# Two-layer trunk: recurrent mixer, windowed attention with sinks, and two MLPs

A Trainium2 kernel in Tile, and a series of changes to it. Each change is traced through the code, then its result is given.

Activations and weights are split into a high part and a remainder, and each projection product is three matmuls that accumulate in PSUM. In attention, step j of `STEPS` takes one head pair and one block of 128 queries: `stage_a` forms scores and exponentials, `stage_b` transposes them into a `pt` tile, and `stage_c` multiplies by the values. A generator supplies projection matmuls that `take` places between those stages, first for queries and keys and then for the `wo1` projection. Tags `A` (33 slots) and `W` (12 slots) hold most SBUF tiles, and tags `P`, `S`, `T`, `O` and `N` share the eight PSUM banks. The framework derives the semaphores from each tile's reads and writes and frees a slot after the tile's last read or write.

## The inputs

The reference program's inputs, by name, type and shape:

~~~text
x_prompt: float32 [1, 1024, 1024]
x_sample: float32 [8, 1, 1024]
state_rglru_h: float32 [1, 8, 1024]
state_rglru_conv: float32 [1, 8, 3, 1024]
cache_swa_k: float32 [1, 8, 128, 4, 64]
cache_swa_v: float32 [1, 8, 128, 4, 64]
norm_mix_g: float32 [2, 1024]
norm_mlp_g: float32 [2, 1024]
lru_w_in: float32 [1, 1024, 2048]
lru_conv_w: float32 [1, 4, 1024]
lru_conv_b: float32 [1, 1024]
lru_w_a: float32 [1, 4, 256, 256]
lru_b_a: float32 [1, 1024]
lru_w_x: float32 [1, 4, 256, 256]
lru_b_x: float32 [1, 1024]
lru_lambda: float32 [1, 1024]
lru_w_out: float32 [1, 1024, 1024]
attn_w_qkv: float32 [1, 1024, 1536]
attn_q_norm: float32 [1, 64]
attn_k_norm: float32 [1, 64]
attn_sinks: float32 [1, 16]
attn_w_out: float32 [1, 1024, 1024]
mlp_w_up: float32 [2, 1024, 4096]
mlp_w_down: float32 [2, 4096, 1024]
~~~

## The kernel

This version passes the check below. Parts that the changes do not touch are left out, as marked.

~~~python
import math
from contextlib import ExitStack
import numpy as np
import concourse.bass as bass
import concourse.tile as tile
from concourse import mybir
from concourse._compat import with_exitstack
F32 = mybir.dt.float32
F32R = mybir.dt.float32r
AF = mybir.ActivationFunctionType
ALU = mybir.AluOpType
PSUM = bass.MemoryType.PSUM
P = 128
D = 1024
M8 = D // P
SEQ = 1024
NS = 8
T = SEQ + NS
CH = T // 3
NCH = 3
DFF = 4096
NB = SEQ // P
HALF = T // 2
NCK = 5
NSP = [14, 15]
CHUNKS = [[range(3 * c, min(3 * c + 3, 14)) for c in range(NCK)],
          [[14, 0, 1]] + [range(3 * c - 1, 3 * c + 2) for c in range(1, NCK)]]
KEPT = [None, 14]
RQ = 2 * P * 3
QT = T // 4
KCOLS = [slice(c * CH, (c + 1) * CH) for c in range(NCH)]
QCOLS = [slice(0, 3 * P), slice(3 * P, 6 * P), slice(6 * P, T)]
NPAIR = DFF // (2 * P)
EPS = 1e-6
MASKED = 256.0 * 1e30
SLOPES = [2.0 ** (-8.0 * (h + 1) / 16.0) for h in range(16)]
HEAD_PERM = [((2 * (t // 4) + u) * 4 + t % 4) for t in range(8) for u in range(2)]
VEC = {}
# ... lines 39 to 47 left out
NVEC = _off
C_DIST, C_ID, C_BLK = 0, 256, 384
NCONST = 512
LRU = [(s[0], int(s[1])) for s in (
    "c1 c0 x4 g0 c2 c3 r0 c4 x5 s0 g1 c5 r1 x7 x6 s1 g2 r2 s2 c7 o5 c6 o0 o1 o3 g3 r3 s3 o6 o2 o4 o7").split()]
@with_exitstack
def trunk(ctx: ExitStack, tc: tile.TileContext, I, O):
    nc = tc.nc
    pe, act, dve, pool, sp = nc.tensor, nc.scalar, nc.vector, nc.gpsimd, nc.sync
    cp = ctx.enter_context(tc.tile_pool(name="cp", bufs=1))
    ap = ctx.enter_context(tc.tile_pool(name="ap", bufs=33))
    wp = ctx.enter_context(tc.tile_pool(name="wp", bufs=12))
    rp = ctx.enter_context(tc.tile_pool(name="rp", bufs=2))
# ... lines 61 to 65 left out
    def swap_banks(name):
        open_banks.close()
        psum["pool"] = open_banks.enter_context(tc.tile_pool(name=name, bufs=8, space=PSUM, reuse_waits="tile"))
    swap_banks("p0")
    def swap_small(name, bufs, width=CH):
        open_small.close()
        small["kind"] = name[0]
        small["width"] = width
        small["pool"] = open_small.enter_context(tc.tile_pool(name=name, bufs=bufs, reuse_waits="tile"))
    swap_small("s0", 9)
    cnt = [0]
    def nm(s):
        cnt[0] += 1
        return f"{s}{cnt[0]}"
    def A(s="a"):
        return ap.tile([P, T], F32, tag="A", name=nm(s))
    def W(s="w"):
        return wp.tile([P, T], F32, tag="W", name=nm(s))
    def S(s="s", n=CH):
        t = small["pool"].tile([P, small["width"]], F32, tag="S", name=nm(s))
        return t if n == small["width"] else t[:, :n]
    BANKS = {"N": 1, "P": 3, "S": 2, "T": 1, "O": 1}
    ring = ["P", "P", "P", "S", "S", "T", "O"]
    turn = [0]
    def B(tag=None):
        if tag is None:
            tag = ring[turn[0] % len(ring)]
            turn[0] += 1
        return psum["pool"].tile([P, 512], F32, tag=tag, bufs=BANKS[tag], name=nm("b" + tag))
    def DB(tag):
        return psum["pool"].tile([P, 1024], F32, tag="D" + tag, bufs=2 if tag == "G" else 1, name=nm("bD"))
    def quarters(x):
        return x.rearrange("p (b c) -> p b c", b=2)
    def inner(d):
        return quarters(d)[:, :, 0:QT]
    def r_(x):
        return x.bitcast(F32R)
    def cs(c):
        return c if isinstance(c, slice) else slice(c * CH, (c + 1) * CH)
    con = cp.tile([P, NCONST], F32, name="con")
    ones = cp.tile([P, P], F32, name="ones")
    pool.memset(ones, 1.0 / D)
    vec = cp.tile([P, NVEC], F32, name="vec")
    aux = cp.tile([P, CH], F32, name="aux")
    act.dma_start(vec, I["vec"])
    ident = con[:, C_ID:C_ID + P]
    blk = con[:, C_BLK:C_BLK + P]
    distM = con[:, C_DIST:C_DIST + 256]
    def V(n, m=0):
        o, _ = VEC[n]
        return vec[:, o + m:o + m + 1]
    def VV(n):
        o, w = VEC[n]
        return vec[:, o:o + w]
    eps = V("eps")
    raws = []
    def fetch(n):
        while len(raws) < min(n, len(units)):
            name, j, src, _ = units[len(raws)]
            direct = name[:2] != "dn" or j < 2
            if not direct and small["kind"] != "q":
                break
            if not direct:
                raws.append(small["pool"].tile([P, RQ], F32, tag="Q", name=nm("raw")))
            elif name[:2] == "ds" and j >= 2:
                raws.append(A("raw"))
            else:
                raws.append(rp.tile([P, D], F32, tag="R", name=nm("raw")))
            with ExitStack() as s:
                if name[:2] == "ds":
                    s.enter_context(tc.issue_after(last[("ds" if j else "dn") + name[2:]]))
                if name in ("k", "q") and j == 0:
                    s.enter_context(tc.issue_after(last["ds0"]))
                ins = sp.dma_start(raws[-1][:, 0:src.shape[1]], src).ins
                if j == 34 or name[:2] == "ds":
                    last[name] = ins
    def split_unit(raw, alloc, eng, parts=1):
        hi, lo = alloc("wh"), alloc("wl")
        for q in range(parts):
            sl = slice(q * D // parts, (q + 1) * D // parts)
            act.copy(r_(hi[:, sl]), raw[:, sl])
            eng.tensor_tensor(r_(lo[:, sl]), raw[:, sl], hi[:, sl], ALU.subtract)
        return hi, lo
    units = []
    loaded = {}
    def add_units(name, src, n, alloc=lambda j: W):
        for j in range(n):
            units.append((name, j, src[j], alloc(j)))
    for o in [("x", m) for m in range(4)] + LRU:
        if o[0] == "g":
            units.append(("gate", o[1], I["w_gate"][o[1]], W))
        elif o[0] in "xo":
            m = o[1] + (8 if o[0] == "x" else 0)
            units.append(("in", m, I["w_in"][m], W))
    add_units("wo0", I["w_out0"], 8, lambda j: W if j < 6 else A)
    for layer in range(2):
        add_units(f"up{layer}", I["w_up"][layer], 2 * NPAIR, lambda j: None)
        for b in range(4 * NCK):
            for j in range(2):
                units.append((f"dn{layer}", 2 * b + j, I[f"w_dn{layer}"][2 * b + j][:, 0:2 * P * len(CHUNKS[layer][b // 4])], None))
        add_units(f"ds{layer}", I[f"w_dn{layer}"][8 * NCK:], 2 * (NPAIR - NSP[layer]), lambda j: W)
        if layer == 0:
            for n, t in (("k", 0), ("q", 0), ("v", 0), ("v", 1), ("q", 1), ("q", 2), ("q", 3), ("k", 1),
                         ("q", 4), ("q", 5), ("q", 6), ("q", 7)):
                units.append((n, t, I["w_qkv"][{"q": 0, "k": 8, "v": 10}[n] + t], W))
            add_units("wo1", I["w_out1"], 8, lambda j: A if j in (2, 3) else W)
    index = {(n, j): k for k, (n, j, _, _) in enumerate(units)}
    nloaded = [0]
    def ensure(k):
        while nloaded[0] <= min(k, len(units) - 1):
            n, j, _, alloc = units[nloaded[0]]
            fetch(nloaded[0] + (4 if n[:2] == "dn" else 2))
            if alloc is None:
                loaded[(n, j)] = raws[nloaded[0]]
            else:
                loaded[(n, j)] = split_unit(raws[nloaded[0]], alloc, dve, 2 if nloaded[0] < 4 else 1)
            nloaded[0] += 1
    def unit(n, j, ahead=2):
        k = index[(n, j)]
        for _ in range(ahead):
            if k + 1 < len(units) and units[k + 1][3] is not None:
                k += 1
        ensure(k)
        return loaded.pop((n, j))
    def passes(w, x):
        (wh, wl), (xh, xl) = w, x
        return ((wh, xh), (wh, xl), (wl, xh))
    def mm_steps(outs, w, xs, chunks, col=lambda k: k * P, ks=None):
        nk = len(xs)
        for k in ks or range(nk):
            for a, (wt, xt) in enumerate(passes(w if isinstance(w, tuple) else w[k], xs[k])):
                for o, c in zip(outs, chunks):
                    last["mm"] = pe.matmul(o, lhsT=r_(wt[:, col(k):col(k) + P]), rhs=r_(xt[:, cs(c)]),
                                           start=(k == 0 and a == 0), stop=(k == nk - 1 and a == 2)).ins
            yield
    def run(steps):
        for _ in steps:
            pass
    def mm_group(*args, **kw):
        run(mm_steps(*args, **kw))
    def banks3(tag=None):
        return [B(tag)[:, :CH] for _ in range(NCH)]
    def proj(w, xs, **kw):
        for c in range(NCH):
            o = B()[:, :CH]
            mm_group([o], w, xs, [c], **kw)
            yield c, o
    last = {}
    def proj_many(ws, xs, evac, cols):
        for c in range(NCH):
            for i, w in enumerate(ws):
                sl = cols[i][c]
                o = B()[:, :sl.stop - sl.start]
                mm_group([o], w, xs, [sl])
                evac(i, c, o)
    def split_act_dve(hi, lo, src, sl, eng=dve):
        act.copy(r_(hi[:, sl]), src)
        eng.tensor_tensor(r_(lo[:, sl]), src, hi[:, sl], ALU.subtract)
    def block_sums(ps, s, w):
        hi, lo = S("shi"), S("slo")
        act.copy(r_(hi), s)
        dve.tensor_tensor(r_(lo), s, hi, ALU.subtract)
        pe.matmul(ps, lhsT=r_(w), rhs=r_(hi), start=True, stop=False)
        pe.matmul(ps, lhsT=r_(w), rhs=r_(lo), start=False, stop=True)
    class SumSq:
        def __init__(self, eng=dve):
            self.eng = eng
            self.last = None
            self.parts = []
        def add(self, x, m):
            s = S("sq")
            sq = act.activation(s, x, AF.Square).ins
            if m in (0, M8 - 1) or (m == M8 // 2 and self.eng is not dve):
                self.parts.append(s)
            else:
                eng = self.eng if m < M8 // 2 else dve
                self.last = eng.tensor_tensor(self.parts[-1], self.parts[-1], s, ALU.add).ins
            return sq, self.last
        def total(self, ps):
            s = self.parts[0]
            for x in self.parts[1:]:
                dve.tensor_tensor(s, s, x, ALU.add)
            block_sums(ps, s, ones)
    def rstd_m2(ps, out=None):
        r0, q = S("r0"), S("q")
        act.activation(q, ps, AF.Ln, bias=eps)
        act.activation(r0, q, AF.Exp, scale=-0.5)
        last["rstd"] = act.activation(q, r0, AF.Square).ins
        dve.scalar_tensor_tensor(q, ps, eps, q, ALU.add, ALU.mult)
        out = r0 if out is None else out
        dve.scalar_tensor_tensor(out, q, -3.0, r0, ALU.add, ALU.mult)
        return out
    def token_factors(ssq, out=None):
        ps = B("N")[:, :CH]
        with tc.high_priority():
            ssq.total(ps)
            return rstd_m2(ps, out)
    def norm_chunk(ssq, xs, gname, hs, c, engs=(dve, dve)):
        r = token_factors(ssq)
        for m in range(M8):
            t = S("t")
            dve.scalar_tensor_tensor(t, xs[m][:, cs(c)], V(gname, m), r, ALU.mult, ALU.mult)
            split_act_dve(hs[m][0], hs[m][1], t, cs(c), engs[m % 2])
    def pin_tables():
        tc.keep_in_program_order(act.preload_act_table_set("natural_log_exp_and_others"))
    def down_steps(w, srcs, xs, gname, hs, before=None, after=None, col=lambda m, k: k * P, early=0):
        for c in range(NCH):
            ssq = SumSq() if gname else None
            held = []
            if c == 0 and early:
                held = banks3("P")
                for m in range(3):
                    before(m, -1)
                    yield from mm_steps([held[m]], w(m), srcs, [c], col=lambda k: col(m, k), ks=range(early))
            for m in range(M8):
                if before:
                    before(m, c)
                o, ks = (held[m], range(early, M8)) if m < len(held) else (B("P" if held and m == 3 else None)[:, :CH], None)
                yield from mm_steps([o], w(m), srcs, [c], col=lambda k: col(m, k), ks=ks)
                dve.tensor_tensor(xs[m][:, cs(c)], o, xs[m][:, cs(c)], ALU.add)
                if after:
                    after(m, c)
                if gname:
                    with tc.high_priority():
                        ssq.add(xs[m][:, cs(c)], m)
            if gname:
                norm_chunk(ssq, xs, gname, hs, c)
    def entry_steps(w, srcs, xs, gname, r, spill, before, after, early=0):
        stats = []
        for c in range(NCH):
            ssq = SumSq()
            held = []
            if c == 0 and early:
                held = banks3("P")
                for m in range(3):
                    before(m, -1)
                    yield from mm_steps([held[m]], w(m), srcs, [c], ks=range(early))
            for m in range(M8):
                if m == 4 and stats:
                    factors(stats.pop(), B("N"))
                before(m, c)
                o, ks = (held[m], range(early, M8)) if m < len(held) else (B("P" if held and m == 3 else None)[:, :CH], None)
                yield from mm_steps([o], w(m), srcs, [c], ks=ks)
                x, y = xs[m][:, cs(c)], S("y")
                dve.tensor_tensor(y, o, x, ALU.add)
                act.dma_start(spill[m][:, cs(c)], y)
                ssq.add(y, m)
                act.activation(x, y, AF.Copy, scale=V(gname, m))
                if c == NCH - 1:
                    after(m)
            stats.append((ssq, r[:, cs(c)]))
        rs["late"] = stats.pop()
    def factors(stat, ps):
        ssq, out = stat
        ssq.total(ps[:, :CH])
        rstd_m2(ps[:, :CH], out)
    def out_proj(name, srcs, xsrc, gname, r, spill, **kw):
        xs, ws = [], []
        def need(n):
            while len(ws) < n:
                m = len(ws)
                ws.append(unit(name, m, 0))
                xs.append(A("x"))
                sp.dma_start(xs[m], xsrc[m])
        rs["tok"] = xs
        return xs, need, entry_steps(lambda m: ws[m], srcs, xs, gname, r, spill, **kw)
    H0, H1 = slice(0, HALF), slice(HALF, T)
    def op_of(src, alloc, n):
        t = alloc("op")
        act.copy(r_(t[:, 0:n]), src)
        dve.tensor_tensor(r_(t[:, n:2 * n]), src, t[:, 0:n], ALU.subtract)
        return t[:, 0:n], t[:, n:2 * n]
    def op_at(hi, lo):
        act.copy(r_(hi), lo)
        dve.tensor_tensor(r_(lo), lo, hi, ALU.subtract)
        return hi, lo
    class TokenOps:
        def __init__(self, xs):
            self.pairs = [(xs[2 * j], xs[2 * j + 1]) for j in range(4)]
            self.ops = {n: [] for n in ("B11", "B21", "T3", "T2", "T1", "T4", "B22")}
        def make(self, name, js=range(4)):
            for j in js:
                self.ops[name].append(getattr(self, name)(*self.pairs[j], j))
        def early(self, m):
            j = m // 2
            if m < 4:
# ... lines 352 to 359 left out
        def B11(self, e, o, j):
            return op_of(e[:, H0], A, HALF)
        def B21(self, e, o, j):
            return op_of(o[:, H0], A, HALF)
        def B22(self, e, o, j):
            return op_of(o[:, H1], A, HALF)
        def T3(self, e, o, j):
            return op_of(e[:, H1], A, HALF)
        def T2(self, e, o, j):
            dve.tensor_tensor(e[:, H1], o[:, H1], e[:, H0], ALU.subtract)
            return op_of(e[:, H1], A, HALF)
        def T1(self, e, o, j):
            return op_of(e[:, H0], A if j else W, HALF)
        def T4(self, e, o, j):
            dve.tensor_tensor(o[:, H0], o[:, H0], e[:, H1], ALU.subtract)
            return op_of(o[:, H0], A, HALF)
    BY = {1: ("A11", "B11"), 2: ("A12", "B21"), 3: ("S4", "B22"), 4: ("A22", "T4"),
          5: ("S1", "T1"), 6: ("S2", "T2"), 7: ("S3", "T3")}
    LOOK = 4
    ORDER = (1, 2, 6, 7, 5, 4, 3)
    FINAL = (1, 2, 6, 7, 5, 3, 4)
    LASTS = (("up", NPAIR - 1), ("dn", 4 * NCK - 1))
    SOON = (8, 9, 10, 11, 12, 13, 15)
    PROG = [("up", q, i) for q in (0, 1) for i in (1, 2)] + [("up", q, i) for i in (3, 7, 6, 5, 4) for q in (0, 1)]
    PROG += [("up", q, i) for q in range(2, NPAIR) for i in (FINAL if ("up", q) in LASTS else ORDER)]
    NUP = len(PROG)
    PROG += [("dn", b, i) for b in range(4 * NCK) for i in (FINAL if ("dn", b) in LASTS else ORDER)]
    SUMS = {"S1": ("A21", "A22", ALU.add), "S2": ("S1", "A11", ALU.subtract),
            "S3": ("A11", "A21", ALU.subtract), "S4": ("A12", "S2", ALU.subtract)}
    class PairWeights:
# ... lines 390 to 418 left out
        def build(self, upto):
            while self.n < min(upto, len(self.builds)):
# ... lines 421 to 426 left out
                self.n += 1
        def take(self, n):
            kind, q, i = PROG[n]
            k = (kind, q), BY[i][0]
            self.build(self.builds.index(k) + 1)
            return self.ops.pop(k)
        def look(self, n):
            kind, q, i = PROG[n]
            if n < 2 * len(ORDER):
                upto = self.builds.index(((kind, q), BY[i][0])) + 1 + LOOK
            else:
                upto = self.builds.index(((kind, q), "A11")) + SOON[ORDER.index(i)]
            self.build(upto)
# ... lines 440 to 449 left out
    def ahead_of_up(tok, pw, m):
        if 1 <= m <= 3:
            pw.build((0, 2, 7, 11)[m])
        tok.early(m)
    def load(src, n):
        t = A("tl")
        pool.dma_start(t[:, n:2 * n], src)
        return t[:, 0:n], t[:, n:2 * n]
    PLACE = {n: slice(k * HALF, (k + 1) * HALF) for k, n in enumerate(("B11", "T3", "B21", "B22", "T1", "T2", "T4"))}
    class Ahead:
        def __init__(self, layer):
            self.sums = hsum[layer]
            self.chunks = CHUNKS[layer]
            self.left = {c: [(BY[i][1], p) for i in ORDER for p in ks if p != KEPT[layer]] for c, ks in enumerate(self.chunks)}
            self.count = {c: len(x) for c, x in self.left.items()}
            self.ops = {c: {n: [] for n in PLACE} for c in range(NCK)}
            self.raw = []
        def fetch(self, c, upto, step):
            done = self.count[c] - len(self.left[c])
            for _ in range(max(0, min(upto - done, len(self.left[c])))):
                name, p = self.left[c].pop(0)
                self.raw.append((step, c, name, load(self.sums[p][:, PLACE[name]], HALF)))
        def split(self, step):
            with tc.issue_after(last["copy"]):
                while self.raw and self.raw[0][0] <= step - 4:
                    _, c, name, t = self.raw.pop(0)
                    self.ops[c][name].append(op_at(*t))
    def sums_of(e, o, to):
        t = small["pool"].tile([P, T], F32, tag="U", name=nm("ts"))
        def put(k, x):
            act.dma_start(to[:, k * HALF:k * HALF + x.shape[1]], x)
# ... lines 481 to 491 left out
    def sums_kept(e, o, ops):
        t = small["pool"].tile([P, T], F32, tag="U", name=nm("ts"))
        def put(name, src):
            ops[name].append(op_of(src, A, HALF))
# ... lines 496 to 510 left out
    xd = []
    def mlp_products(layer, tok, pw, r, spill, acc, gnext, after):
        ahead = Ahead(layer)
        nsp, rest = NSP[layer], 2 * (NPAIR - NSP[layer])
# ... lines 515 to 518 left out
        def last_tile(k):
            lo, hi = A("hdl"), A("hdh")
            pool.dma_start(lo, hid[layer][k])
            return hi, lo
# ... lines 523 to 606 left out
    def attention(hs):
        qg = cp.tile([P, 1], F32, name="qg")
        kg = cp.tile([P, 1], F32, name="kg")
        nsink = cp.tile([P, 16], F32, name="nsink")
        nsink_row = cp.tile([P, 1], F32, name="nsink_row")
# ... lines 612 to 619 left out
        den = [cp.tile([P, 4], F32, name=f"den{i}") for i in range(4)]
        fac = [cp.tile([P, 6 * NB], F32, name=f"fac{i}") for i in range(3)]
        halves = blk[:, 0:P:P // 2]
        def take_out(o):
            s, x = S("sq"), S("x")
            act.activation(s, o, AF.Square)
            act.copy(x, o)
            return s, x
        def qk_norm(sx, gcol):
            s, x = sx
            st = B("N")[:, :CH]
            pe.matmul(st, lhsT=blk, rhs=s, start=True, stop=True)
            r = rstd_m2(st)
            dve.scalar_tensor_tensor(x, x, gcol, r, ALU.mult, ALU.mult)
            return x
# ... lines 635 to 637 left out
        def parts(x):
            hi = S("hi")
            act.copy(r_(hi), x)
            dve.tensor_tensor(r_(x), x, hi, ALU.subtract)
            return hi, x
        def factors_of(y, x, st, q):
            act.activation(q, st, AF.Ln, bias=eps)
            act.activation(y, q, AF.Exp, scale=-0.5)
            act.activation(q, y, AF.Square)
            dve.scalar_tensor_tensor(q, st, eps, q, ALU.add, ALU.mult)
            dve.scalar_tensor_tensor(y, q, -3.0, y, ALU.add, ALU.mult)
            dve.scalar_tensor_tensor(x, st, eps, y, ALU.add, ALU.mult)
# ... lines 650 to 667 left out
        stq = {}
        def q_stats(t, c, s, part=False):
            if c == 0 or part:
                stq[t] = B("N")
# ... lines 672 to 678 left out
        def q_evac(t, c, ps):
            q_stats(t, c, q_take(t, c, ps), True)
        def k_evac(p, c, sx):
# ... lines 682 to 684 left out
            if c == 2:
# ... lines 686 to 689 left out
                pool.tensor_copy(ks[:, p, :], k[:, SEQ - o:T - o])
            for n, x in enumerate(parts(k)):
                for u, own in enumerate((lower, upper)):
                    for half in (lower, upper):
                        sp.dma_start(kst[p][u][n][half, cs(c)], x[own, :])
        done = {("q", 0), ("k", 0)}
        def proj_steps(tag, w, cols, take, evac):
            ps = [B("P")[:, :sl.stop - sl.start] for sl in cols]
            for k in range(M8):
                for a, (wt, xt) in enumerate(passes(w, hs[k])):
                    for c, sl in enumerate(cols):
                        pe.matmul(ps[c], lhsT=r_(wt[:, k * P:k * P + P]), rhs=r_(xt[:, sl]),
                                  start=(k == 0 and a == 0), stop=(k == M8 - 1 and a == 2))
                    yield
            sx = [take(c, o) for c, o in enumerate(ps)]
            yield
            for c in range(NCH):
                evac(c, sx[c])
                yield
            done.add(tag)
        v_tiles = [(W("vh"), W("vl")) for _ in range(2)]
        vnew = tc.dram_tile([2, D], F32, name="vnew")
        def vblk(b, p):
            h = b // 4
            o = (b % 4) * 256 + p * P
            return [x[:, o:o + P] for x in v_tiles[h]]
        def v_proj():
            w = [unit("v", 0, 1), unit("v", 1, 1)]
            def mms(o, sl):
                n = 0
                for k in range(M8):
                    wh, wl = w[k // 4]
                    xh, xl = hs[k]
                    ws = slice((k % 4) * 256, (k % 4) * 256 + 256)
                    for xt, wt in ((xh, wh), (xh, wl), (xl, wh)):
                        pe.matmul(o, lhsT=r_(xt[:, sl]), rhs=r_(wt[:, ws]), start=(n == 0), stop=(n == 3 * M8 - 1))
                        n += 1
            for b2 in range(NB // 2):
                ps = B("S")
                for j in range(2):
# ... lines 730 to 735 left out
                if b2 == 3:
                    vo = S("vo")
                    act.copy(vo[:, :256], ps[:, 256:512])
                    sp.dma_start(O["v"], vo[:, :256])
            ps = B("T")
            mms(ps[:NS, :256], slice(SEQ, T))
            vo = S("vo")
            act.copy(vo[:NS, :256], ps[:NS, :256])
            sp.dma_start(vnew.rearrange("h (n j) -> (h n) j", n=4), vo[:NS, :256])
        bias2 = A("bias")
        ses = [W("se"), W("se")]
        ses = [x[:, h * 514:h * 514 + 514].rearrange("p (u k) -> p u k", u=2) for x in ses for h in range(2)]
        outs = {}
        ohl = {}
        STEPS = [(t, b) for t in range(6) for b in range(NB)]
        STEPS += [(t, b) for t, lo, up in ((6, 0, 4), (7, 0, 4), (6, 4, 8), (7, 4, 8)) for b in range(lo, up)]
        J7 = STEPS.index((7, 3)) + 2
        osm = aux[:, 2 * P:2 * P + 8 * NS].rearrange("p (t n) -> p t n", t=8)
        live = {}
        def heads(t):
            p, i = divmod(t, 4)
            return [(2 * p + u) * 4 + i for u in range(2)]
        def stage_a(j):
            t, b = STEPS[j]
            p, i = divmod(t, 4)
            se, dn, s = ses[j % 4], den[j % 4], B("S")
            hd = heads(t)
            k0 = max(b - 1, 0) * P
            n = P if b == 0 else 2 * P
            f = fac[t % 3]
            for u in range(2):
                o = (j % 2) * 512 + u * 256
                pool.tensor_scalar(bias2[:, o + 256 - n:o + 256], distM[:, 256 - n:256], f[:, 2 * NB + 2 * b + u:2 * NB + 2 * b + u + 1],
                                   0.25 * SLOPES[hd[u]], ALU.mult, ALU.mult)
            pool.tensor_copy(se[:, :, 256], nsink[:, hd[0]:hd[1] + 1:4])
            for u in range(2):
                for a, y in enumerate(kst[p][u]):
                    pe.matmul(s[:, u * 256:u * 256 + 256], lhsT=r_(qs[t][u][:, b * P:b * P + P]), rhs=r_(y[:, k0:k0 + 256]),
                              start=(a == 0), stop=(a == 1))
            for u in range(2):
                o = (j % 2) * 512 + u * 256 + 256
                dve.tensor_tensor_reduce(
                    se[:, u, 256 - n:256], s[:, u * 256:u * 256 + n], bias2[:, o - n:o],
                    scale=f[:, 2 * b + u:2 * b + u + 1], scalar=nsink[:, hd[u]:hd[u] + 1], op0=ALU.add, op1=ALU.min, accum_out=dn[:, u:u + 1])
                act.activation(se[:, u, 256 - n:257], se[:, u, 256 - n:257], AF.Exp, scale=-1.0,
                               bias=dn[:, u:u + 1], accum_out=dn[:, 2 + u:3 + u])
            dve.reciprocal(dn[:, 2:4], dn[:, 2:4])
            for u in range(2):
                e = se[:, u, 256 - n:256]
                pool.tensor_scalar(e, e, dn[:, 2 + u:3 + u], 0.0, ALU.mult, ALU.add)
        def stage_b(j):
            b = STEPS[j][1]
            se, pt = ses[j % 4], B("T")
            first = 1 if b == 0 else 0
            for h in range(first, 2):
                for u in range(2):
                    pe.transpose(pt[:, h * 256 + u * P:h * 256 + u * P + P], se[:, u, h * P:h * P + P], ident)
            pw = W("pt")
            hi, lo = pw[:, 0:512], pw[:, 512:1024]
            d = slice(256 * first, 512)
            act.copy(r_(hi[:, d]), pt[:, d])
            dve.tensor_tensor(r_(lo[:, d]), pt[:, d], hi[:, d], ALU.subtract)
            live["pt", j] = (hi, lo)
        def stage_c(j):
            t, b = STEPS[j]
            p = t // 4
            if b == 0 and t < 6:
                outs[t] = A("o")
            if b % 2 == 0:
                live["o"] = B("O")
            op = live["o"]
            hi, lo = live.pop(("pt", j))
            first = 1 if b == 0 else 0
            o = op[:, (b % 2) * 256:(b % 2) * 256 + 256]
            n = 0
            for h in range(first, 2):
                vh, vl = vblk(b - 1 + h, p)
                d = slice(h * 256, h * 256 + 256)
                for x, y in ((vh, hi), (vh, lo), (vl, hi)):
                    pe.matmul(o, lhsT=r_(x), rhs=r_(y[:, d]), start=(n == 0), stop=(n == 3 * (2 - first) - 1))
                    n += 1
            if b % 2 == 1:
                dst = slice((b - 1) * P, (b + 1) * P)
                for u in range(2):
                    h = slice(64 * u, 64 * u + 64)
                    src = op[h, :].rearrange("p (b u q) -> p b u q", b=2, u=2)[:, :, u, :]
                    d = [x[h, dst].rearrange("p (b q) -> p b q", b=2) for x in ((outs[t],) if t < 6 else ohl[t])]
                    if t < 6:
                        (dve.tensor_copy if u else act.copy)(d[0], src)
                    else:
                        last["o"] = act.copy(r_(d[0]), src).ins
                        dve.tensor_tensor(r_(d[1]), src, d[0], ALU.subtract)
        kc, vc, zs = [], [], []
        def load_cache():
            z = S("z")
            sp.dma_start(z[:, 129:257], I["dist_s"])
            zs.append(z)
            for p in range(2):
                kt = A("kc")
                kv = kt[:, :D].rearrange("p (n j) -> p n j", n=NS)
                sp.dma_start(kv[:, :, 0:127], I["k_cache"][p])
                dve.tensor_copy(kv[:, :, 127], ks[:, p, :])
                sp.dma_start(O["ks"][p], kt[:, :D])
                kc.append(kv)
            for h in range(2):
                vt = A("vc")
                vv = vt[:, :D].rearrange("p (n j) -> p n j", n=4)
                for part in (slice(0, 112), slice(112, 127)):
                    sp.dma_start(vv[part], I["v_cache"][part, 4 * h:4 * h + 4, :])
                sp.dma_start(vt[127:128, :D], vnew[h:h + 1, :])
                sp.dma_start(O["vs"][h], vt[:, :D])
                vc.append(vv)
        def samples():
            sq, qn = S("sq"), S("qn")
# ... lines 850 to 852 left out
            dd = cp.tile([P, 5], F32, name="dd")
# ... lines 854 to 858 left out
            for n in range(NS):
                for p in range(2):
                    o = n * 16 + p * 8
                    pe.matmul(st[:, o:o + 8], lhsT=kc[p][:, n, :], rhs=qblk[:, n, p, :, :].rearrange("p u i -> p (u i)"),
                              start=True, stop=True)
                    yield
            sb = S("ssb")
            dve.tensor_copy(sb[:, :P], st[:, :P])
# ... lines 867 to 870 left out
            dve.tensor_copy(z[:, 128:129], nsink_row)
            dve.tensor_tensor_reduce(z[:, 0:P], st2[:, :P], z[:, 129:257], scale=dd[:, 2:3], scalar=nsink_row[:, 0:1],
                                     op0=ALU.add, op1=ALU.min, accum_out=dd[:, 0:1])
            e = S("e")
            act.activation(e[:, 0:P + 1], z[:, 0:P + 1], AF.Exp, scale=-1.0, bias=dd[:, 0:1], accum_out=dd[:, 1:2])
            dve.reciprocal(dd[:, 1:2], dd[:, 1:2])
            dve.tensor_scalar(e[:, 0:P], e[:, 0:P], dd[:, 1:2], None, ALU.mult)
            st3 = B("N")
            pe.transpose(st3[:, :P], e[:, :P], ident)
            dve.tensor_copy(sb[:, P:2 * P], st3[:, :P])
            yield from range(8)
            st4 = B("N")
            for n in range(NS):
                for p in range(2):
                    o = n * 16 + p * 8
                    pe.matmul(st4[:, o:o + 8], lhsT=vc[n // 4][:, n % 4, p * P:p * P + P], rhs=sb[:, P + o:P + o + 8],
                              start=True, stop=True)
                    yield
            dve.tensor_copy(sb[:, :P], st4[:, :P])
            sv = sb[:, :P].rearrange("p (n q u i) -> p n q u i", n=NS, q=2, u=2)
# ... lines 891 to 895 left out
        with tc.issue_after(last["copy"]):
            wk, wq = unit("k", 0, 1), unit("q", 0, 1)
        proj_many([wk, wq], hs, lambda i, c, o: q_evac(0, c, o) if i else k_evac(0, c, take_out(o)), (KCOLS, QCOLS))
        v_proj()
        def filler():
            for t in range(1, 8):
                if t == 4:
                    yield from proj_steps(("k", 1), unit("k", 1, 1), KCOLS, lambda c, o: take_out(o), lambda *a: k_evac(1, *a))
                yield from proj_steps(("q", t), unit("q", t, 1 if t < 7 else 0), QCOLS, lambda *a, t=t: q_take(t, *a),
                                      lambda *a, t=t: q_stats(t, *a))
        def split_o(t, sl):
            if t not in ohl:
                ohl[t] = (A("oh"), A("ol"))
            split_act_dve(ohl[t][0], ohl[t][1], outs[t][:, sl], sl)
        def between(m, c):
            if c < 0 or (m, c) == (3, 0):
                need(m + 1)
            if m >= 4 and c == 0:
                need(min(m + 2, M8))
            if (m, c) == (6, 0):
                load_cache()
            if (m, c) == (1, 1):
                side.append(samples())
            if (m, c) == (0, 2):
                for t in range(8):
                    split_act_dve(ohl[t][0], ohl[t][1], osm[:, t, :], slice(SEQ, T))
        side = []
        fill = filler()
        def take(n):
            for _ in range(n):
                next(fill, None)
        NJ = 8 * NB
        AHEAD, T0, T1, TF, J0, TA, TB, EK = 2, 24, 7, 4.35, 50, 3, 4, 6
        take(T0)
        for j in range(AHEAD):
            stage_a(j)
            take(T1)
        took = 0
        for j in range(NJ):
            if j + AHEAD < NJ:
                while ("q", STEPS[j + AHEAD][0]) not in done:
                    take(1)
                stage_a(j + AHEAD)
            n = int((j + 1) * TF) - int(j * TF) if j < J0 else 0 if j <= J0 + 5 else min(TA, 3 * EK - took) if j < J7 else min(TB, 32 - took)
            if j >= J0:
                took += n
            take(n // 2)
            stage_b(j)
            take(n - n // 2)
            if j > 0:
                stage_c(j - 1)
            if j == J0:
                run(fill)
            if j == 47:
                ohl[6], ohl[7] = [(A("oh"), A("ol")) for _ in range(2)]
            if J0 <= j < J0 + 6:
                split_o(j - J0, cs(0))
            if J0 <= j < J0 + 8 and (j - J0) % 2:
                ensure(index["wo1", (j - J0) // 2])
            if j == J0 + 5:
                srcs = [ohl[t] for t in range(8)]
                r1 = A("rt")
                rs["r1"] = r1
                xs, need, fill = out_proj("wo1", srcs, spill, "g_mlp1", r1, spill1, before=between, after=ahead(1), early=EK)
        take(32 - took)
        stage_c(NJ - 1)
        for t in range(6):
            with tc.issue_after(last["o"]):
                split_o(t, slice(CH, SEQ))
        for _ in fill:
            for s in side:
                next(s, None)
        return xs
    warm, wo = S("warm"), B("N")
    pool.memset(warm[:, :P], 1.0)
    for _ in range(9):
        pe.matmul(wo[:, :P], lhsT=warm[:, :P], rhs=warm[:, :P], start=True, stop=True)
    xs = [A("x") for _ in range(M8)]
    raws += [A("raw") for _ in range(2)]
    order = {}
    def queue(eng, op, *a, **kw):
        with ExitStack() as s:
            if eng in order:
                s.enter_context(tc.issue_after(order[eng]))
            order[eng] = op(*a, **kw).ins
    def put_x(eng, ms, c):
        for m in ms:
            queue(eng, eng.dma_start, xs[m][:, cs(c)], I["xT"][m][:, cs(c)])
    def put_w(q):
        queue(sp, sp.dma_start, raws[q // 2][:, 512 * (q % 2):512 * (q % 2) + 512], I["w_first"][q])
    put_x(act, (1, 2, 3), 0)
    put_x(sp, (0,), 0)
    put_w(0)
    put_w(1)
    put_x(sp, (4, 5), 0)
    put_w(2)
    put_x(sp, (6, 7), 0)
    put_w(3)
    with tc.issue_after(order[sp]):
        fetch(4)
    for c in (1, 2):
        put_x(sp, range(M8), c)
    order.pop(act)
    pin_tables()
# ... lines 1000 to 1003 left out
    sp8 = cp.tile([P, M8], F32, name="sp8")
    nsp8 = cp.tile([P, M8], F32, name="nsp8")
    soft = S("soft")
    lam, with_e, with_z = VV("lam"), soft[:, 0:M8], soft[:, M8:2 * M8]
    act.activation(with_e, lam, AF.Abs)
    act.activation(with_e, with_e, AF.Exp, scale=-1.0)
    pool.tensor_scalar(with_z, with_e, 1.0, 2.0, ALU.mult, ALU.add)
    dve.reciprocal(with_z, with_z)
# ... lines 1012 to 1018 left out
    pool.tensor_scalar(sp8, sp8, 16.0, 0.0, ALU.mult, ALU.add)
    pool.tensor_scalar(with_e, lam, -8.0, 0.0, ALU.mult, ALU.max)
    pool.tensor_tensor(sp8, sp8, with_e, ALU.add)
    pool.tensor_scalar(nsp8, sp8, -1.0, 0.0, ALU.mult, ALU.add)
    rx = A("rt")
    def tokens(c, ms):
        for m in ms:
            x, (hi, lo), g = xs[m][:, cs(c)], hs[m], V("g_mix0", m)
            queue(act, act.activation, r_(hi[:, cs(c)]), x, AF.Copy, scale=g)
            queue(dve, dve.scalar_tensor_tensor, r_(lo[:, cs(c)]), x, g, hi[:, cs(c)], ALU.mult, ALU.subtract)
    def squares(c):
        ssq = SumSq()
        with tc.issue_after(order[act]), tc.issue_after(order[dve]):
            for m in range(M8):
                sq, add = ssq.add(xs[m][:, cs(c)], m)
                order[act], order[dve] = sq, add or order[dve]
        return ssq
    def factor(ssq, c):
        with tc.issue_after(last["mm"]):
            token_factors(ssq, rx[:, cs(c)])
    queue(sp, sp.dma_start, con, I["con"])
    cst = cp.tile([P, M8, 3, NS], F32, name="cst")
# ... lines 1041 to 1043 left out
    h0 = cp.tile([P, M8, NS], F32, name="h0")
# ... lines 1045 to 1054 left out
    IN_W = (2, 3, 5, 6, 7)
    def conv_evac(m, c, o):
        if c == 0:
            xrc[m] = (A("xr"), (W if m in IN_W else A)("xc"))
        xr, xc = xrc[m]
        with tc.high_priority():
            last["xr", m] = dve.tensor_tensor(xr[:, cs(c)], o, rx[:, cs(c)], ALU.mult).ins
        act.activation(xc[:, cs(c)], xr[:, cs(c)], AF.Identity, scale=V("cw3", m), bias=V("cb", m))
# ... lines 1063 to 1074 left out
    def xr_stage(m):
        for c, o in proj(unit("in", 8 + m, 3), hs):
            conv_evac(m, c, o)
# ... lines 1078 to 1099 left out
        def flush():
            for x in [x for x in pending if x[1] <= ready[0]]:
                pending.remove(x)
                conv_evac(*x)
# ... lines 1104 to 1183 left out
    hsum = [tc.dram_tile([NSP[i], P, 7 * HALF], F32, name=f"hsum{i}") for i in range(2)]
    def ahead(layer):
        pw = rs[layer] = PairWeights(layer)
        def f(m):
            if m == 0:
                rs["tok"] = TokenOps(rs["tok"])
            ahead_of_up(rs["tok"], pw, m)
        return f
    def mlp(layer, r, spill, gnext, after):
        swap_banks(f"pu{layer}")
        return mlp_products(layer, rs.pop("tok"), rs.pop(layer), r, None, spill, gnext, after)
# ... lines 1195 to 1197 left out
    def keep(m, c):
        act.dma_start(spill[m][:, cs(c)], xd[m][:, cs(c)])
    hs = mlp(0, r0, spill0, "g_mix1", keep)
    attention(hs)
    def store(m, c):
        sp.dma_start(O["y"][m][:, cs(c)], xd[m][:, cs(c)])
    mlp(1, rs["r1"], spill1, None, store)
_OUT_SHAPES = {
# ... lines 1206 to 1224 left out
def _mtiles(w):
    k, n = w.shape
    return w.reshape(k // P, P, n // P, P).transpose(2, 1, 0, 3).reshape(n // P, P, k)
def _pair_blocks(w):
    k, n = w.shape
    t = w.reshape(k // 256, 2, P, n // 256, 2, P).transpose(3, 4, 1, 2, 0, 5).reshape(n // 256, 2, 2, P, 2 * k // 4)
    xy = np.stack([np.stack([t[:, 1, 0], t[:, 0, 0]], 2), np.stack([t[:, 0, 1], t[:, 1, 1]], 2)], 1)
    return xy.reshape(n // P, P, k)
def _down_units(w, chunks):
    out = []
    pairs = w.reshape(NPAIR, 2 * P, -1)
    for ks in chunks:
        b = _pair_blocks(np.concatenate([pairs[k] for k in ks]))
        out.append(np.concatenate([b, np.zeros((len(b), P, D - b.shape[2]), b.dtype)], 2))
    rest = w[2 * P * sum(len(c) for c in chunks):]
    return np.concatenate(out + [rest.reshape(len(rest) // P, P, D)])
def _layout(a):
# ... lines 1242 to 1258 left out
    def put(n, v):
        o, w = VEC[n]
        vec[:, o:o + w] = v
# ... lines 1262 to 1272 left out
    put("qg", np.tile(f("attn_q_norm")[0], 2)[:, None])
    put("kg", np.tile(f("attn_k_norm")[0], 2)[:, None])
# ... lines 1275 to 1288 left out
def _build(arrays):
    import concourse.bacc as bacc
    nc = bacc.Bacc("TRN2", target_bir_lowering=False, num_devices=1)
    I = {n: nc.dram_tensor(n, a.shape, mybir.dt.from_np(a.dtype), kind="ExternalInput").ap() for n, a in arrays.items()}
    O = {n: nc.dram_tensor("o_" + n, s, F32, kind="ExternalOutput").ap() for n, s in _OUT_SHAPES.items()}
# ... lines 1294 to 1317 left out
~~~

## The check

Each version is built for the chip and then run in the instruction-level simulator with its race detector on. The run must end, and the outputs must be finite and agree with the reference within bounds. A version can fail by a data race (a PSUM bank conflict among them), a semaphore race, a deadlock, NaN or inf, wrong values, a read of memory that it has not written, or a refusal by the build. The simulator fills memory that was never written with NaN and refuses most reads of bytes that still belong to an earlier tile. Tile gives a tile its slot at its first write; tiles of one tag take their slots in the order in which the code first writes them, while other ready work may be reordered; a deadlock over slots is found when the kernel is built.

## Change 1, to the kernel above

~~~diff
--- before.py
+++ after.py
@@ -168,7 +168,7 @@
             for n, t in (("k", 0), ("q", 0), ("v", 0), ("v", 1), ("q", 1), ("q", 2), ("q", 3), ("k", 1),
                          ("q", 4), ("q", 5), ("q", 6), ("q", 7)):
                 units.append((n, t, I["w_qkv"][{"q": 0, "k": 8, "v": 10}[n] + t], W))
-            add_units("wo1", I["w_out1"], 8, lambda j: A if j in (2, 3) else W)
+            add_units("wo1", I["w_out1"], 8, lambda j: A if j in (3, 4) else W)
     index = {(n, j): k for k, (n, j, _, _) in enumerate(units)}
     nloaded = [0]
     def ensure(k):
@@ -290,7 +290,7 @@
                         ssq.add(xs[m][:, cs(c)], m)
             if gname:
                 norm_chunk(ssq, xs, gname, hs, c)
-    def entry_steps(w, srcs, xs, gname, r, spill, before, after, early=0):
+    def entry_steps(w, srcs, xs, gname, r, spill, before, after, early=(), grow=None):
         stats = []
         for c in range(NCH):
             ssq = SumSq()
@@ -299,7 +299,9 @@
                 held = banks3("P")
                 for m in range(3):
                     before(m, -1)
-                    yield from mm_steps([held[m]], w(m), srcs, [c], ks=range(early))
+                for k in range(early):
+                    for m in range(3):
+                        yield from mm_steps([held[m]], w(m), srcs, [c], ks=(k,))
             for m in range(M8):
                 if m == 4 and stats:
                     factors(stats.pop(), B("N"))
@@ -313,6 +315,8 @@
                 act.activation(x, y, AF.Copy, scale=V(gname, m))
                 if c == NCH - 1:
                     after(m)
+            if r is None:
+                r = rs["r1"] = A("rt")
             stats.append((ssq, r[:, cs(c)]))
         rs["late"] = stats.pop()
     def factors(stat, ps):
@@ -321,12 +325,12 @@
         rstd_m2(ps[:, :CH], out)
     def out_proj(name, srcs, xsrc, gname, r, spill, **kw):
         xs, ws = [], []
-        def need(n):
+        def need(n, weights=False):
             while len(ws) < n:
-                m = len(ws)
-                ws.append(unit(name, m, 0))
+                ws.append(unit(name, len(ws), 0))
+            while len(xs) < n and not weights:
                 xs.append(A("x"))
-                sp.dma_start(xs[m], xsrc[m])
+                sp.dma_start(xs[-1], xsrc[len(xs) - 1])
         rs["tok"] = xs
         return xs, need, entry_steps(lambda m: ws[m], srcs, xs, gname, r, spill, **kw)
     H0, H1 = slice(0, HALF), slice(HALF, T)
@@ -908,8 +912,10 @@
                 ohl[t] = (A("oh"), A("ol"))
             split_act_dve(ohl[t][0], ohl[t][1], outs[t][:, sl], sl)
         def between(m, c):
-            if c < 0 or (m, c) == (3, 0):
-                need(m + 1)
+            if c < 0:
+                need(m + 1, True)
+            if (m, c) in ((0, 0), (3, 0)):
+                need(max(m + 1, 3))
             if m >= 4 and c == 0:
                 need(min(m + 2, M8))
             if (m, c) == (6, 0):
@@ -925,39 +931,37 @@
             for _ in range(n):
                 next(fill, None)
         NJ = 8 * NB
-        AHEAD, T0, T1, TF, J0, TA, TB, EK = 2, 24, 7, 4.35, 50, 3, 4, 6
+        AHEAD, T0, T1, TF, J0, TA, TB, EK = 2, 24, 7, 3.85, 50, 3, 4, 6
         take(T0)
         for j in range(AHEAD):
             stage_a(j)
             take(T1)
-        took = 0
+        srcs = [None] * 8
         for j in range(NJ):
             if j + AHEAD < NJ:
                 while ("q", STEPS[j + AHEAD][0]) not in done:
                     take(1)
                 stage_a(j + AHEAD)
-            n = int((j + 1) * TF) - int(j * TF) if j < J0 else 0 if j <= J0 + 5 else min(TA, 3 * EK - took) if j < J7 else min(TB, 32 - took)
-            if j >= J0:
-                took += n
+            if j == J0:
+                run(fill)
+                xs, need, fill = out_proj("wo1", srcs, spill, "g_mlp1", None, spill1, before=between, after=ahead(1), early=EK)
+                for t in (6, 7):
+                    srcs[t] = ohl[t] = (A("oh"), A("ol"))
+            if j < J0:
+                n = int((j + 1) * TF) - int(j * TF)
+            else:
+                if j < J0 + 6:
+                    split_o(j - J0, cs(0))
+                    srcs[j - J0] = ohl[j - J0]
+                n = TA if j < J0 + EK else 0 if j < J7 else TB
+            if j in (J0 - 5, J0 - 3, J0 - 1, J0 + 8):
+                ensure(index["wo1", min((j - J0 + 5) // 2, 3)])
             take(n // 2)
             stage_b(j)
             take(n - n // 2)
             if j > 0:
                 stage_c(j - 1)
-            if j == J0:
-                run(fill)
-            if j == 47:
-                ohl[6], ohl[7] = [(A("oh"), A("ol")) for _ in range(2)]
-            if J0 <= j < J0 + 6:
-                split_o(j - J0, cs(0))
-            if J0 <= j < J0 + 8 and (j - J0) % 2:
-                ensure(index["wo1", (j - J0) // 2])
-            if j == J0 + 5:
-                srcs = [ohl[t] for t in range(8)]
-                r1 = A("rt")
-                rs["r1"] = r1
-                xs, need, fill = out_proj("wo1", srcs, spill, "g_mlp1", r1, spill1, before=between, after=ahead(1), early=EK)
-        take(32 - took)
+        take(6)
         stage_c(NJ - 1)
         for t in range(6):
             with tc.issue_after(last["o"]):
~~~

The change starts the `wo1` projection at `J0`, interleaves its `held` accumulations, loads its weights earlier with units 3 and 4 in tag `A`, and creates `r1` after the first chunk. Two things are to be checked: whether each `srcs` entry is filled before `entry_steps` reads it, and whether tag `W` has a slot for every `pt` tile beside `v_tiles`, `ses` and the loaded `wo1` weights.

`srcs` starts as eight `None`. At j = 50 entries 6 and 7 become the `ohl` pairs, and j = 50 to 55 each set `srcs[j - J0]` before `take(n // 2)`. The early loop yields three times per `k` and `TA` is 3, so `k` = j - 50 meets a filled entry.

Tag `W` has 12 slots. `v_tiles` hold 4 and `ses` 2; the filler's 8 × 28 = 224 steps are spent by j = 48 (38 + 188), so `q` weights hold none. `ensure` puts units 0, 1 and 2 of `wo1` in `W` at j = 45, 47 and 49: 12 of 12. `stage_b(49)` then has no slot for `pt`.

`stage_c(49)` needs that `pt` before `v_tiles` can finish. The one `T` bank stays full, so `stage_b(50)` and its read of `ses` stop. The units are read through chunk 2, which needs `ohl[6]` columns from later `stage_c` calls. The build deadlocks. Uncapped `TB` also reaches `need(6)` at j = 60, adding unit 5 to `W`, but j = 49 is written first.

Verdict: it deadlocks.

Result: the version deadlocked.

~~~text
DeadlockException: Deadlock detected!
Tile bT1727_14562 (needed by I-14563, InstMatmult from kernel.py::796) is waiting for a slot of tag 'T' of pool 'pd0' (bufs=1); all of that tag's slots are held by bT1714_14521.
Tile pt1715_14526 (needed by I-14527, InstTensorCopy from kernel.py::800) is waiting for a slot of tag 'W' of pool 'wp' (bufs=12); all of that tag's slots are held by se1306_11366, se1307_11367, vh1301_11360, vh1303_11362, vl1302_11361, vl1304_11363, wh1680_14309, wh1690_14397, wh1712_14517, wl1681_14310, wl1691_14398, wl1713_14518.
Tile raw1790_15035 (needed by I-15036, InstDMACopy from kernel.py::139) is waiting for a slot of tag 'R' of pool 'rp' (bufs=2); all of that tag's slots are held by raw1711_14515, raw1770_14904.
[cut]
~~~

## Change 2, to the kernel above

~~~diff
--- before.py
+++ after.py
@@ -168,7 +168,7 @@
             for n, t in (("k", 0), ("q", 0), ("v", 0), ("v", 1), ("q", 1), ("q", 2), ("q", 3), ("k", 1),
                          ("q", 4), ("q", 5), ("q", 6), ("q", 7)):
                 units.append((n, t, I["w_qkv"][{"q": 0, "k": 8, "v": 10}[n] + t], W))
-            add_units("wo1", I["w_out1"], 8, lambda j: A if j in (2, 3) else W)
+            add_units("wo1", I["w_out1"], 8, lambda j: A if j == 1 else W)
     index = {(n, j): k for k, (n, j, _, _) in enumerate(units)}
     nloaded = [0]
     def ensure(k):
@@ -299,7 +299,9 @@
                 held = banks3("P")
                 for m in range(3):
                     before(m, -1)
-                    yield from mm_steps([held[m]], w(m), srcs, [c], ks=range(early))
+                for k in range(early):
+                    for m in range(3):
+                        yield from mm_steps([held[m]], w(m), srcs, [c], ks=(k,))
             for m in range(M8):
                 if m == 4 and stats:
                     factors(stats.pop(), B("N"))
@@ -313,6 +315,8 @@
                 act.activation(x, y, AF.Copy, scale=V(gname, m))
                 if c == NCH - 1:
                     after(m)
+            if r is None:
+                r = rs["r1"] = A("rt")
             stats.append((ssq, r[:, cs(c)]))
         rs["late"] = stats.pop()
     def factors(stat, ps):
@@ -321,12 +325,12 @@
         rstd_m2(ps[:, :CH], out)
     def out_proj(name, srcs, xsrc, gname, r, spill, **kw):
         xs, ws = [], []
-        def need(n):
+        def need(n, weights=False):
             while len(ws) < n:
-                m = len(ws)
-                ws.append(unit(name, m, 0))
+                ws.append(unit(name, len(ws), 0))
+            while len(xs) < n and not weights:
                 xs.append(A("x"))
-                sp.dma_start(xs[m], xsrc[m])
+                sp.dma_start(xs[-1], xsrc[len(xs) - 1])
         rs["tok"] = xs
         return xs, need, entry_steps(lambda m: ws[m], srcs, xs, gname, r, spill, **kw)
     H0, H1 = slice(0, HALF), slice(HALF, T)
@@ -908,8 +912,10 @@
                 ohl[t] = (A("oh"), A("ol"))
             split_act_dve(ohl[t][0], ohl[t][1], outs[t][:, sl], sl)
         def between(m, c):
-            if c < 0 or (m, c) == (3, 0):
-                need(m + 1)
+            if c < 0:
+                need(m + 1, True)
+            if (m, c) in ((0, 0), (3, 0)):
+                need(max(m + 1, 3))
             if m >= 4 and c == 0:
                 need(min(m + 2, M8))
             if (m, c) == (6, 0):
@@ -925,39 +931,37 @@
             for _ in range(n):
                 next(fill, None)
         NJ = 8 * NB
-        AHEAD, T0, T1, TF, J0, TA, TB, EK = 2, 24, 7, 4.35, 50, 3, 4, 6
+        AHEAD, T0, T1, TF, J0, TA, TB, EK = 2, 24, 7, 3.85, 50, 3, 4, 6
         take(T0)
         for j in range(AHEAD):
             stage_a(j)
             take(T1)
-        took = 0
+        srcs = [None] * 8
         for j in range(NJ):
             if j + AHEAD < NJ:
                 while ("q", STEPS[j + AHEAD][0]) not in done:
                     take(1)
                 stage_a(j + AHEAD)
-            n = int((j + 1) * TF) - int(j * TF) if j < J0 else 0 if j <= J0 + 5 else min(TA, 3 * EK - took) if j < J7 else min(TB, 32 - took)
-            if j >= J0:
-                took += n
+            if j == J0:
+                run(fill)
+                xs, need, fill = out_proj("wo1", srcs, spill, "g_mlp1", None, spill1, before=between, after=ahead(1), early=EK)
+                for t in (6, 7):
+                    srcs[t] = ohl[t] = (A("oh"), A("ol"))
+            if j < J0:
+                n = int((j + 1) * TF) - int(j * TF)
+            else:
+                if j < J0 + 6:
+                    split_o(j - J0, cs(0))
+                    srcs[j - J0] = ohl[j - J0]
+                n = TA if j < J0 + EK else 0 if j < J7 else TB
+            if j in (J0 - 5, J0 - 3, J0 - 1, J0 + 8):
+                ensure(index["wo1", min((j - J0 + 5) // 2, 3)])
             take(n // 2)
             stage_b(j)
             take(n - n // 2)
             if j > 0:
                 stage_c(j - 1)
-            if j == J0:
-                run(fill)
-            if j == 47:
-                ohl[6], ohl[7] = [(A("oh"), A("ol")) for _ in range(2)]
-            if J0 <= j < J0 + 6:
-                split_o(j - J0, cs(0))
-            if J0 <= j < J0 + 8 and (j - J0) % 2:
-                ensure(index["wo1", (j - J0) // 2])
-            if j == J0 + 5:
-                srcs = [ohl[t] for t in range(8)]
-                r1 = A("rt")
-                rs["r1"] = r1
-                xs, need, fill = out_proj("wo1", srcs, spill, "g_mlp1", r1, spill1, before=between, after=ahead(1), early=EK)
-        take(32 - took)
+        take(6)
         stage_c(NJ - 1)
         for t in range(6):
             with tc.issue_after(last["o"]):
~~~

The change starts the `wo1` projection at `J0`, interleaves its `held` accumulations, puts only weight unit 1 in tag `A`, and delays the `xs` loads and `r1`. Two things are to be checked: whether tag `W` has a slot for each `pt` tile up to the last `stage_b`, and whether tag `A` has slots for unit 1 of `wo1` when it is split.

`v_tiles` hold 4 of the 12 `W` slots and `ses` 2. Units 0 and 2 of `wo1` add 4 at j = 45 and 49, so two slots rotate among `pt` tiles, each freed by its `stage_c`. At j = 58 `ensure` splits unit 3, also in `W`, into those two: 12 of 12. `stage_b(58)` has no slot for `pt`.

`stage_c(58)` needs that `pt` before `v_tiles` can finish. The single `T` bank stays full, so `stage_b(59)` and its read of `ses[3]` stop. With it stops `stage_a(63)`, which rewrites `ses[3]`, so `bias2` keeps an `A` slot that `xs` tiles wait for. The units are read through chunk 2, which needs `ohl` columns from later `stage_c` calls. The circle is closed and the build deadlocks.

Unit 1 is split at j = 47 in tag `A`. The `hs` reads end at filler step 220, reached in that j, and need nothing of `wo1`; that place holds. `need(6)` at j = 60 would add units 4 and 5 to `W`, after j = 58.

Verdict: it deadlocks.

Result: the version deadlocked.

~~~text
DeadlockException: Deadlock detected!
Tile x1763_14854 (needed by I-14855, InstDMACopy from kernel.py::333) is waiting for a slot of tag 'A' of pool 'ap' (bufs=33); all of that tag's slots are held by bias1305_11365, kh1510_12994, kh1512_12996, kl1511_12995, kl1513_12997, o1405_12193, o1452_12572, o1499_12951, o1569_13396, o1616_13777, o1666_14159, oh1718_14548, oh1720_14550, oh1722_14552, oh1730_14601, oh1736_14644, oh1741_14688, oh1747_14728, oh1752_14774, ol1719_14549, ol1721_14551, ol1723_14553, ol1731_14602, ol1737_14645, ol1742_14689, ol1748_14729, ol1753_14775, q01694_14415, q11695_14416, wh1690_14397, wl1691_14398, x1761_1 [cut]
Tile bT1782_14978 (needed by I-14979, InstMatmult from kernel.py::796) is waiting for a slot of tag 'T' of pool 'pd0' (bufs=1); all of that tag's slots are held by bT1775_14923.
[cut]
~~~

## Change 3, to the kernel above

~~~diff
--- before.py
+++ after.py
@@ -168,7 +168,7 @@
             for n, t in (("k", 0), ("q", 0), ("v", 0), ("v", 1), ("q", 1), ("q", 2), ("q", 3), ("k", 1),
                          ("q", 4), ("q", 5), ("q", 6), ("q", 7)):
                 units.append((n, t, I["w_qkv"][{"q": 0, "k": 8, "v": 10}[n] + t], W))
-            add_units("wo1", I["w_out1"], 8, lambda j: A if j in (2, 3) else W)
+            add_units("wo1", I["w_out1"], 8, lambda j: A if j in (1, 3) else W)
     index = {(n, j): k for k, (n, j, _, _) in enumerate(units)}
     nloaded = [0]
     def ensure(k):
@@ -299,7 +299,9 @@
                 held = banks3("P")
                 for m in range(3):
                     before(m, -1)
-                    yield from mm_steps([held[m]], w(m), srcs, [c], ks=range(early))
+                for k in range(early):
+                    for m in range(3):
+                        yield from mm_steps([held[m]], w(m), srcs, [c], ks=(k,))
             for m in range(M8):
                 if m == 4 and stats:
                     factors(stats.pop(), B("N"))
@@ -321,12 +323,12 @@
         rstd_m2(ps[:, :CH], out)
     def out_proj(name, srcs, xsrc, gname, r, spill, **kw):
         xs, ws = [], []
-        def need(n):
+        def need(n, weights=False):
             while len(ws) < n:
-                m = len(ws)
-                ws.append(unit(name, m, 0))
+                ws.append(unit(name, len(ws), 0))
+            while len(xs) < n and not weights:
                 xs.append(A("x"))
-                sp.dma_start(xs[m], xsrc[m])
+                sp.dma_start(xs[-1], xsrc[len(xs) - 1])
         rs["tok"] = xs
         return xs, need, entry_steps(lambda m: ws[m], srcs, xs, gname, r, spill, **kw)
     H0, H1 = slice(0, HALF), slice(HALF, T)
@@ -908,8 +910,10 @@
                 ohl[t] = (A("oh"), A("ol"))
             split_act_dve(ohl[t][0], ohl[t][1], outs[t][:, sl], sl)
         def between(m, c):
-            if c < 0 or (m, c) == (3, 0):
-                need(m + 1)
+            if c < 0:
+                need(m + 1, True)
+            if (m, c) in ((0, 0), (3, 0)):
+                need(max(m + 1, 3))
             if m >= 4 and c == 0:
                 need(min(m + 2, M8))
             if (m, c) == (6, 0):
@@ -925,38 +929,39 @@
             for _ in range(n):
                 next(fill, None)
         NJ = 8 * NB
-        AHEAD, T0, T1, TF, J0, TA, TB, EK = 2, 24, 7, 4.35, 50, 3, 4, 6
+        AHEAD, T0, T1, TF, J0, TA, TB, EK = 2, 24, 7, 3.85, 50, 3, 4, 6
         take(T0)
         for j in range(AHEAD):
             stage_a(j)
             take(T1)
-        took = 0
+        took, srcs = 0, [None] * 8
         for j in range(NJ):
             if j + AHEAD < NJ:
                 while ("q", STEPS[j + AHEAD][0]) not in done:
                     take(1)
                 stage_a(j + AHEAD)
-            n = int((j + 1) * TF) - int(j * TF) if j < J0 else 0 if j <= J0 + 5 else min(TA, 3 * EK - took) if j < J7 else min(TB, 32 - took)
-            if j >= J0:
+            if j == J0:
+                run(fill)
+                r1 = A("rt")
+                rs["r1"] = r1
+                xs, need, fill = out_proj("wo1", srcs, spill, "g_mlp1", r1, spill1, before=between, after=ahead(1), early=EK)
+                for t in (6, 7):
+                    srcs[t] = ohl[t] = (A("oh"), A("ol"))
+            if j < J0:
+                n = int((j + 1) * TF) - int(j * TF)
+            else:
+                if j < J0 + 6:
+                    split_o(j - J0, cs(0))
+                    srcs[j - J0] = ohl[j - J0]
+                n = min(TA, 3 * EK - took) if j < J7 else min(TB, 32 - took)
                 took += n
+            if j in (J0 - 5, J0 - 3, J0 - 1, J0 + 7):
+                ensure(index["wo1", min((j - J0 + 5) // 2, 3)])
             take(n // 2)
             stage_b(j)
             take(n - n // 2)
             if j > 0:
                 stage_c(j - 1)
-            if j == J0:
-                run(fill)
-            if j == 47:
-                ohl[6], ohl[7] = [(A("oh"), A("ol")) for _ in range(2)]
-            if J0 <= j < J0 + 6:
-                split_o(j - J0, cs(0))
-            if J0 <= j < J0 + 8 and (j - J0) % 2:
-                ensure(index["wo1", (j - J0) // 2])
-            if j == J0 + 5:
-                srcs = [ohl[t] for t in range(8)]
-                r1 = A("rt")
-                rs["r1"] = r1
-                xs, need, fill = out_proj("wo1", srcs, spill, "g_mlp1", r1, spill1, before=between, after=ahead(1), early=EK)
         take(32 - took)
         stage_c(NJ - 1)
         for t in range(6):
~~~

The change starts the `wo1` projection at `J0`, interleaves its `held` accumulations by `k`, loads weights earlier with units 1 and 3 in tag `A`, and delays the `xs` loads. Two things are to be checked: whether tag `A` has slots for unit 1 of `wo1` while `hs` is still read, and whether tag `W` keeps a slot for each `pt` tile.

Unit 1 is split at j = 47. The filler reads `hs` up to step 220 of 224; 38 steps precede the loop, and `take(n // 2)` at j = 47 reaches 220. Those matmuls need nothing of `wo1`, so unit 1 can wait for `hs` without a circle. Afterwards `bias2` takes 1 slot, `outs` 6, eight `ohl` pairs 16 and unit 1 2. Counting the four `kst[1]` operands and the pairs `qs[6]` and `qs[7]` as `A` tiles too gives 33, the tag's size. Unit 3 (j = 57), `xs` and the first write of `r1` queue behind; no attention stage reads them, so they can wait for slots: those of `qs[6]` come free as `stage_a(59)` finishes, those of `qs[7]`, `kst[1]` and `bias2` as `stage_a(63)` does, and those of `outs` after the loop.

In `W`, `v_tiles` hold 4, `ses` 2, units 0 and 2 4: 10 of 12, as the last `q` weights are read by j = 47 and unit 2 comes at j = 49. Each `pt` is freed by `stage_c(j)`, written before `stage_b(j + 2)`, so two slots suffice. `took` stops at 32 = 18 early + 6 + 8 for `m` = 3, so `need(6)` at `m` = 4, which loads units 4 and 5, follows `stage_c(63)`. Every `pt` gets its slot.

Verdict: it passes the check.

Result: the version passed the check.

## Change 4, to the kernel above

~~~diff
--- before.py
+++ after.py
@@ -168,7 +168,7 @@
             for n, t in (("k", 0), ("q", 0), ("v", 0), ("v", 1), ("q", 1), ("q", 2), ("q", 3), ("k", 1),
                          ("q", 4), ("q", 5), ("q", 6), ("q", 7)):
                 units.append((n, t, I["w_qkv"][{"q": 0, "k": 8, "v": 10}[n] + t], W))
-            add_units("wo1", I["w_out1"], 8, lambda j: A if j in (2, 3) else W)
+            add_units("wo1", I["w_out1"], 8, lambda j: A if j in (1, 3) else W)
     index = {(n, j): k for k, (n, j, _, _) in enumerate(units)}
     nloaded = [0]
     def ensure(k):
@@ -299,7 +299,9 @@
                 held = banks3("P")
                 for m in range(3):
                     before(m, -1)
-                    yield from mm_steps([held[m]], w(m), srcs, [c], ks=range(early))
+                for k in range(early):
+                    for m in range(3):
+                        yield from mm_steps([held[m]], w(m), srcs, [c], ks=(k,))
             for m in range(M8):
                 if m == 4 and stats:
                     factors(stats.pop(), B("N"))
@@ -321,12 +323,12 @@
         rstd_m2(ps[:, :CH], out)
     def out_proj(name, srcs, xsrc, gname, r, spill, **kw):
         xs, ws = [], []
-        def need(n):
+        def need(n, weights=False):
             while len(ws) < n:
-                m = len(ws)
-                ws.append(unit(name, m, 0))
+                ws.append(unit(name, len(ws), 0))
+            while len(xs) < n and not weights:
                 xs.append(A("x"))
-                sp.dma_start(xs[m], xsrc[m])
+                sp.dma_start(xs[-1], xsrc[len(xs) - 1])
         rs["tok"] = xs
         return xs, need, entry_steps(lambda m: ws[m], srcs, xs, gname, r, spill, **kw)
     H0, H1 = slice(0, HALF), slice(HALF, T)
@@ -908,8 +910,10 @@
                 ohl[t] = (A("oh"), A("ol"))
             split_act_dve(ohl[t][0], ohl[t][1], outs[t][:, sl], sl)
         def between(m, c):
-            if c < 0 or (m, c) == (3, 0):
-                need(m + 1)
+            if c < 0:
+                need(m + 1, True)
+            if (m, c) in ((0, 0), (3, 0)):
+                need(max(m + 1, 3))
             if m >= 4 and c == 0:
                 need(min(m + 2, M8))
             if (m, c) == (6, 0):
@@ -925,7 +929,7 @@
             for _ in range(n):
                 next(fill, None)
         NJ = 8 * NB
-        AHEAD, T0, T1, TF, J0, TA, TB, EK = 2, 24, 7, 4.35, 50, 3, 4, 6
+        AHEAD, T0, T1, TF, J0, TA, TB, EK = 2, 24, 7, 3.85, 50, 3, 4, 6
         take(T0)
         for j in range(AHEAD):
             stage_a(j)
~~~

The change interleaves the `held` accumulations by `k`, moves `wo1` unit 2 to tag `W` and unit 1 to `A`, loads the first `xs` tiles later, and lowers `TF`. Two things are to be checked: whether the three `held` sums stay independent and complete across interleaved steps, and whether tags `W` and `A` can give `pt`, `wo1` and `xs` tiles slots in written order.

`banks3("P")` gives `held` three [P, 512] F32 tiles, one 2 KiB bank each. `ks=(k,)` leaves `nk` at 8, so `start` is set only at `k` = 0, first pass. The Trainium skill's PSUM page states that a first matmul clears written-bits only in its own bank, so interleaving disturbs no other sum. Each sum gets 6 × 3 early matmuls, then 2 × 3 from `range(early, M8)`: all 24. `srcs` is filled at j = 55, before the first step at j = 56; `k` = 6 starts with step 19 at j = 60, after `stage_c(55)`.

In `W`, `v_tiles` hold 4, `ses` 2, units 0 and 2 4, leaving two slots for `pt(j)` and `pt(j + 1)`. With `TF` 3.85 the filler's 224 steps still end before j = 50 (38 + 192). The 32 steps end with `m` = 3, so `need(6)` follows `stage_c(63)`. In `A`, unit 1 is written at j = 53, after the last `hs` read; with `bias2`, six `outs`, eight `ohl` pairs and, counted as `A` tiles too, the four `kst[1]` operands and the pairs `qs[6]` and `qs[7]`, it makes 33, the tag's size. Unit 3 is written at j = 57 and `xs` from j = 60; no attention stage reads them, so they can wait for tiles such as `qs[6]` and `bias2`, which finish at `stage_a(59)` and `stage_a(63)`. No circle forms.

Verdict: it passes the check.

Result: the version passed the check.
